# A change to a kernel

A Trainium2 kernel in raw Bass. Each change is traced through the code before it is run; then its result is given, and at the end why.

## The inputs

From the reference program:

~~~python
D_MODEL = 1024
BATCH = 1
SEQ = 512
DEPTH = 2
GRID_W = 64
CTX_LEN = 256
EPS = 1e-6
F_GROUPS = 4
F_GROUP_DIM = D_MODEL // 16
F_WIDTH = F_GROUPS * F_GROUP_DIM
M_HEADS = 4
M_HEAD_DIM = 3 * D_MODEL // 32
M_WIDTH = M_HEADS * M_HEAD_DIM
M_CHUNK = 64
K_CONV = 5
A_HEADS = 4
A_NOPE = 64
A_ROPE = 32
A_V = 3 * D_MODEL // 32
A_WIDTH = A_HEADS * A_V
Q_LORA = D_MODEL // 4
KV_LORA = D_MODEL // 8
Q_BLOCK = 128
ROPE_THETA = 10000.0
MLP_HIDDEN = 4 * D_MODEL
IN_WIDTHS = (F_WIDTH, M_WIDTH, M_WIDTH, M_WIDTH, M_WIDTH, 4 * M_HEADS, Q_LORA, KV_LORA, A_ROPE)
IN_WIDTH = F_WIDTH + 4 * M_WIDTH + 4 * M_HEADS + Q_LORA + KV_LORA + A_ROPE
MIX_WIDTH = F_WIDTH + M_WIDTH + A_WIDTH
HEAD_DIM = 64
A_Q_HEADS = 8
A_KV_HEADS = 2
B_GROUPS = ((128, 1), (512, 4), (2048, 16))
B_HEADS = 4
N_B = len(B_GROUPS)
D_FF = 4 * D_MODEL
A_Q_W = A_Q_HEADS * HEAD_DIM
A_KV_W = A_KV_HEADS * HEAD_DIM
B_W = B_HEADS * HEAD_DIM
IN_W = sum(IN_SIZES)
_drawn_inputs = setup_inputs
def setup_inputs(seed=0):
    out = dict(first_inputs(seed))
    for name, value in second_inputs(seed + 1).items():
        if name != "x":
            out[name + "_2"] = value
    return out
def setup_inputs(seed=0):
    import zlib
    import numpy as np
    out = dict(_drawn_inputs(seed))
    spreads = {}
    factors = {'g_norm1': 8.0,
     'g_norm2': 4.667,
     'g_mlstm': 8.0,
     'g_q_norm': 8.0,
     'g_kv_norm': 8.0,
     'g_final': 3.007,
     'g_mix_2': 4.308,
     'q_norm_a_2': 8.0,
     'k_norm_a_2': 8.0,
     'q_norm_b_2': 8.0,
     'k_norm_b_2': 8.0}
    for name, (base, spread) in spreads.items():
        noise = np.random.default_rng([zlib.crc32(name.encode()), seed]).standard_normal(out[name].shape)
        drawn = base * np.exp(spread * noise) if base else spread * noise
        out[name] = __import__('jax').numpy.asarray(drawn.astype(out[name].dtype))
    for name, factor in factors.items():
        out[name] = (out[name] * factor).astype(out[name].dtype)
    return out
~~~

## The kernel

This version passes the check below. Parts that the changes do not touch are left out, as marked.

~~~python
from contextlib import ExitStack, contextmanager
import concourse.bass as bass
from concourse import mybir
P = 128
D = 1024
KC = D // P
S = 512
C = 256
T_ALL = S + C
NT = S // P
NTC = T_ALL // P
SH, CH = S // 2 + 1, C // 2 + 1
EPS = 1e-6
MH, MD = 4, 96
NOPE, ROPE, AV = 64, 32, 96
# ... lines 16 to 18 left out
TILE = 2048
PAIR_COLS = 1024
HEADW = MH * (2 * P + NOPE + AV)
PCOLS = 128
NEG = -1e30
PB, PG1, PG2, PGQ, PGKV, PBI, PBF, PCONV, PGM = 0, 48, 56, 64, 66, 67, 68, 69, 109
# ... lines 25 to 36 stand in the diff
class Tally:
    def __init__(self, engine, name, per_pass):
# ... lines 39 to 46 left out
    def next(self, key, k=1):
        self.count[key] = self.count.get(key, 0) + k
        return self._value(key)
    def now(self, key, more=0):
# ... lines 51 to 71 left out
def program(nc, io, per_pass):
    with ExitStack() as ctx:
        def sb(name, shape, dt=F32):
            return ctx.enter_context(nc.sbuf_tensor(name, shape, dt))
        def sem(name):
            return ctx.enter_context(nc.semaphore(name))
# ... lines 78 to 83 left out
        w_lo = [sb(f"w_lo{i}", [P, TILE], F32R) for i in range(2)]
        raw = [sb(f"raw{i}", [P, TILE]) for i in range(2)]
        arena = sb("arena", [P, ARENA])
        ident = sb("ident", [P, P])
        ones = sb("ones", [P, P])
# ... lines 89 to 94 stand in the diff
        gain = sb("gain", [P, 2, KC, 2])
        gfin = sb("gfin", [P, KC])
        eps = sb("eps", [P, 1])
        small = sb("small", [P, 80])
        mxg = sb("mxg", [P, 32])
        shift = sb("shift", [P, KC, 4], F32R)
        pp = [ctx.enter_context(nc.psum_tensor(f"pair{i}", [P, PAIR_COLS], F32)) for i in range(4)]
# ... lines 102 to 105 left out
        def area(off, *shape, parts=P):
            n = 1
            for s in shape:
                n *= s
            assert off + n <= ARENA, (off, shape)
            v = arena[0:parts, off:off + n]
            if len(shape) == 2:
                v = v.rearrange("p (a b) -> p a b", b=shape[1])
            if len(shape) == 3:
                v = v.rearrange("p (a b c) -> p a b c", b=shape[1], c=shape[2])
            return v
        raw_in = [sem(f"raw_in{i}") for i in range(2)]
        w_hi_done = sem("w_hi_done")
        w_lo_done = sem("w_lo_done")
# ... lines 120 to 122 left out
        pair_free = [sem(f"pair_free{i}") for i in range(4)]
# ... lines 124 to 126 left out
        own_dve = sem("own_dve")
        own_pool = sem("own_pool")
        const_in = {n: sem(f"const_in_{n}") for n in ("start", "fourier", "mla", "gqa", "dilated", "mask", "prm")}
# ... lines 130 to 135 stand in the diff
        act_dve = sem("act_dve")
# ... lines 137 to 168 left out
        x_in = sem("x_in")
# ... lines 170 to 176 left out
        first_out = sem("first_tile_times_root")
# ... lines 178 to 185 stand in the diff
        max_done = sem("max_reduced")
# ... lines 187 to 196 left out
        dl_masked = sem("dilated_scores_masked")
# ... lines 198 to 209 stand in the diff
        n_t = [area((4 + i) * T_ALL, T_ALL) for i in range(4)]
# ... lines 211 to 400 left out
        def _(sp):
            t = Tally(sp, "sp", per_pass)
# ... lines 403 to 426 stand in the diff
                        sp.wait_ge(w_lo_done, t.next(w_lo_done))
                        sp.dma_start(raw[slot][:], io["wt"][i * 2 + (first + slot)]).then_inc(raw_in[slot], 16)
            def weight_tile(i):
                sp.wait_ge(w_lo_done, t.next(w_lo_done))
                sp.dma_start(raw[i % 2][:], io["wt"][i]).then_inc(raw_in[i % 2], 16)
            def partners(n, qs, qg):
                for i in range(n):
                    sp.wait_ge(rope_gained, t.next(rope_gained))
                    for at in range(0, P, 64):
                        for a, b in ((at, at + 32), (at + 32, at)):
                            sp.dma_start(qs[i][a:a + 32, :], qg[i][b:b + 32, :]).then_inc(rope_partner[i], 16)
            def rotated(first):
# ... lines 439 to 442 left out
                for pr in range(2):
                    for i in range(3 if pr == 0 else 6):
                        if pr or i:
# ... lines 446 to 452 stand in the diff
            for slot in range(2):
                sp.wait_ge(raw_in[slot], 16 * (n_tiles // 2))
            for j in range(KC):
                sp.wait_ge(out_ready, j + 1)
                sp.dma_start(io["out"][:, j, :], x[:, j, 0:S]).then_inc(out_done, 16)
            sp.wait_ge(phase, N_PHASES * 4)
            sp.wait_ge(out_done, 16 * KC)
        @block.tensor
        def _(pe):
            t = Tally(pe, "pe", per_pass)
            pe.sem_inc(tile_used, 2)
            pe.sem_inc(mod_used, MOD_FIRST)
# ... lines 465 to 468 left out
            def barrier():
                pe.drain().then_inc(phase, 1)
                pe.wait_ge(phase, t.next(phase, 4))
                pe.sem_inc(phase_seen, 1)
            def take_pair(p):
                pe.wait_ge(pair_free[p], t.next(pair_free[p]))
            def pair_read(p):
                pe.wait_ge(pair_free[p], t.now(pair_free[p], 1))
            def tile():
                slot = t.tile % 2
                t.tile += 1
                pe.wait_ge(w_lo_done, t.next("w_pe") + 2)
# ... lines 481 to 483 left out
            def feature_job(w, kc, rows, c0, m, width, rhs, n, p, signal, k_wait=None):
# ... lines 485 to 512 left out
            def raw_first_jobs(w, outs, n, spread, places, shift_pair, signals, double=False):
                sum_pair, sums = places[0][0], sum_products(places, double)
                for k in range(KC):
                    pe.wait_ge(x_split, t.next(x_split))
                    his, los = (raw_pieces(t6, th, k, n, spread) for t6, th in ((u6_hi, h_hi), (u6_lo, h_lo)))
                    for c, out in enumerate(outs):
                        for i, (a, r) in enumerate(((w[0], his), (w[0], los), (w[1], his))):
                            for m, (v, lo, hi, _) in enumerate(r):
                                first = k == 0 and i == 0
# ... lines 522 to 544 left out
            def plain_job(p, parts, signal):
                take_pair(p)
                for out, a, b, first, last in parts:
                    mm = pe.matmul(out, a, b, start=first, stop=last)
                if signal is not None:
                    mm.then_inc(signal, 1)
# ... lines 551 to 603 stand in the diff
                pe.wait_ge(fourier_split, t.next(fourier_split))
            def out_proj(kc, rows, n, tiles, per_tile, c_wide, k_wait):
                j = 0
                for _ in range(tiles):
# ... lines 608 to 656 left out
            def fourier(n):
# ... lines 658 to 664 left out
                    first_jobs(w, (pp[0], pp[1]), n, (job_act, tile_used))
# ... lines 666 to 673 stand in the diff
                    tok = slice(i * P, (i + 1) * P)
# ... lines 675 to 690 left out
            def mlstm(n):
                ctx_q = n > S
                barrier()
# ... lines 694 to 713 left out
                barrier()
# ... lines 715 to 726 left out
                for h in range(MH):
# ... lines 728 to 740 left out
                    def scores(j):
                        p = S_PAIR[j]
                        key = slice(258 + j * P, 258 + (j + 1) * P) if j < NT else slice((j - NT) * P, (j - NT + 1) * P)
                        parts = [(pp[p][:, 0:S], co[1][:, key], co[0][:, 258:258 + S], True, True)]
# ... lines 745 to 748 left out
                    for j in range(NTC):
# ... lines 750 to 753 left out
                        for d in range(2):
                            pe.wait_ge(weighted, t.next(weighted))
                            for lo, hi in spans(j, d, ctx_q)[0]:
                                for at in range(lo, hi, P):
                                    i = at // P
                                    col = i * 97 if i < NT else S + (i - NT) * 97
# ... lines 760 to 1037 left out
                def turn(b):
                    pe.wait_ge(dl_max, t.next(dl_max))
                    take_unit(b)
                    for a in range(2):
                        for c in range(NT):
                            mm = pe.transpose(dil_unit(b)[0:2, a, c * P:(c + 1) * P], d_mx[a][:, c, :], ident[:])
                    mm.then_inc(dl_scores, 1)
# ... lines 1045 to 1176 left out
            barrier()
# ... lines 1178 to 1191 left out
            barrier()
        @block.scalar
        def _(act):
# ... lines 1195 to 1198 left out
            def barrier():
                act.drain().then_inc(phase, 1)
                act.wait_ge(phase, t.next(phase, 4))
                act.sem_inc(phase_seen, 1)
            def finish(ins, *signals):
                ins.then_inc(own_act, 1)
                act.wait_ge(own_act, t.next(own_act))
                for s in signals:
                    act.sem_inc(s, 1)
            def split():
                slot = t.tile % 2
                t.tile += 1
                act.wait_ge(raw_in[slot], t.next(raw_in[slot], 16))
                act.wait_ge(tile_used, t.next("split"))
                act.activation(w_hi[slot][:], raw[slot][:], ACT.Copy).then_inc(w_hi_done, 1)
            def job(last=False, ahead=0):
                if last:
                    act.wait_ge(tile_used, t.now("split", 1 - ahead))
                else:
                    act.wait_ge(job_act, t.next(job_act))
            def rsqrt_mean(out, psum, width, p, to=act_dve):
                finish(act.activation(out, psum, ACT.Ln, bias=eps[0:out.shape[0], 0:1], scale=1.0 / width),
                       *([pair_free[p]] if p is not None else []))
                act.activation(out, out, ACT.Exp, scale=-0.5).then_inc(to, 1)
            def exp_table():
                act.preload_act_table_set("natural_log_exp_and_others")
            def load_mod(layer, slots, i, s, slot=None):
                slot = s if slot is None else slot
                act.dma_start(slots[slot].rearrange("p a b -> p (a b)"),
                              io["modw"][i * len(slots) + (layer * MODT + s)]).then_inc(mod_in[slot], 16)
# ... lines 1229 to 1274 stand in the diff
                act.activation(n_sq[j % 2][:, 0:n], x[:, j, 0:n], ACT.Square).then_inc(act_dve if j < KC - 1 else last_sq, 1)
            def shift_high(which):
                act.activation(shift[:, :, 0:2], mod[:, 24 * which:24 * which + 8, :], ACT.Copy).then_inc(act_dve, 1)
# ... lines 1278 to 1288 left out
            def raw_norm(n, which, places, r, ring, first=None, early=None, double=False):
# ... lines 1290 to 1294 left out
                if double:
                    act.activation(n_r[:, 0:S], r[:, 0:S], ACT.Exp, scale=-1.0).then_inc(act_dve, 1)
                    act.activation(first_root, halves(r[:, 0:S]), ACT.Exp, scale=-0.5)
                    act.wait_ge(dve_act, t.next(dve_act))
                    act.activation(n_r[:, 0:S], n_r[:, 0:S], ACT.Ln, bias=eps[:, 0:1], scale=1.0 / D).then_inc(act_dve, 1)
                    act.wait_ge(dve_act, t.next(dve_act))
                act.activation(r[:, 0:n], r[:, 0:n], ACT.Exp, scale=-0.5).then_inc(act_dve, 1)
                if early:
                    early()
                for j in range(KC):
# ... lines 1305 to 1310 left out
                        act.wait_ge(tile_used, t.now("split", 1))
                    for s, (a, b) in enumerate(segments(n)):
                        ins = act.activation(h_hi[:, j, a:b], ring[j % 4][:, a:b], ACT.Identity,
# ... lines 1314 to 1320 stand in the diff
                for j in range(KC):
                    act.wait_ge(dve_act, t.next(dve_act))
                    for s, (a, b) in enumerate(segments(n)):
                        ins = act.activation(h_hi[:, j, a:b], n_t[j % 4][:, a:b], ACT.Identity,
                                             bias=mod[:, 24 * which + j, s:s + 1])
                    ins.then_inc(act_dve, 1)
            def mlp(n, layer):
# ... lines 1328 to 1365 left out
                if layer < 3:
                    act.dma_start(prm[:], io["prm"][layer + 1]).then_inc(const_in["prm"], 16)
# ... lines 1368 to 1377 left out
            def fourier_constants():
                act.dma_start(arena[:, 8 * T_ALL:8 * T_ALL + F_CONST], io["fconst"]).then_inc(const_in["fourier"], 16)
# ... lines 1380 to 1397 left out
            def mlstm(n):
                ctx_q = n > S
                nt = n // P
                barrier()
# ... lines 1402 to 1494 left out
                            act.wait_ge(tile_used, t.now("split", 2))
# ... lines 1496 to 1813 left out
        def _(dve):
            t = Tally(dve, "dve", per_pass)
            dve.sem_inc(w_lo_done, 2)
# ... lines 1817 to 1824 left out
            dve.sem_inc(mod_folded, MOD_RING)
            def barrier():
                dve.drain().then_inc(phase, 1)
                dve.wait_ge(phase, t.next(phase, 4))
                dve.sem_inc(phase_seen, 1)
            def finish(ins, *signals):
                ins.then_inc(own_dve, 1)
                dve.wait_ge(own_dve, t.next(own_dve))
                for s in signals:
                    dve.sem_inc(s, 1)
            def split():
                slot = t.tile % 2
                t.tile += 1
                t.next("split")
                dve.wait_ge(w_hi_done, t.next(w_hi_done))
                dve.tensor_tensor(w_lo[slot][:], raw[slot][:], w_hi[slot][:].bitcast(F32), ALU.subtract)\
                   .then_inc(w_lo_done, 1)
            def job(last=False):
                if last:
                    dve.wait_ge(tile_used, t.now("split", 1))
# ... lines 1845 to 1883 left out
            def add_square(j, n):
                if j == KC - 1:
                    dve.sem_inc(sq_free, 1)
                    return
                heard()
                if j == 0:
                    ins = dve.tensor_copy(n_acc[:, 0:n], n_sq[0][:, 0:n])
                else:
                    ins = dve.tensor_tensor(n_acc[:, 0:n], n_acc[:, 0:n], n_sq[j % 2][:, 0:n], ALU.add)
                finish(ins, sq_free, *([dve_pe] if j == KC - 2 else []))
            def out_proj(n, tiles, per_tile, squares=False):
                j = 0
                for _ in range(tiles):
                    split()
                    for c in range(per_tile):
# ... lines 1899 to 1915 stand in the diff
                for a in range(2):
                    for v in range(vectors):
                        w = mod_ring[s][:, a, :]
                        ins = dve.tensor_tensor_reduce(out=w if v == vectors - 1 else fold_products[:, a, :], in0=w,
                                                       in1=crow[:, v, :], scale=1.0, scalar=0.0, op0=ALU.mult, op1=ALU.add,
                                                       accum_out=ring_sum[:, 2 * s + a, v:v + 1])
                finish(ins, mod_folded)
            def gather(i, vectors):
# ... lines 1924 to 1926 left out
                else:
                    ins = dve.tensor_copy(mod_sum[:, bass.ds(at, 2 * MOD_RING), :],
                                          ring_sum[:, :, 0:1].to_broadcast([P, 2 * MOD_RING, 2]))
                finish(ins)
            def first_mod():
                heard()
# ... lines 1933 to 1969 stand in the diff
                dve.wait_ge(const_in["prm"], t.next("prm", 16))
                set_half(0, PG1, mod_sum, layer == 1)
            def raw_norm(n, which, r, ring, first=None, double=False):
# ... lines 1973 to 2001 left out
            def first_rope():
                shift_sum(2)
                for c, col in enumerate((PKA, PQA)):
                    dve.tensor_tensor(scaled_bias[:, c:c + 1], bias[:, c, 0:1], prm[:, col:col + 1], ALU.mult)
                for c in range(2):
# ... lines 2007 to 2013 stand in the diff
                def scaled(j):
                    if j >= 4:
                        dve.wait_ge(h_ready, t.now(h_ready) - (KC - j + 3))
                    for s, (a, b) in enumerate(segments(n)):
                        ins = dve.scalar_tensor_tensor(ring[j % 4][:, a:b], x[:, j, a:b], gain[:, which, j, s:s + 1],
# ... lines 2019 to 2036 left out
            def mlp(n, layer):
                vectors = 2 if layer == 0 else 1
                def ring_fold(s, i):
                    if layer < 3:
# ... lines 2041 to 2048 stand in the diff
                            first_hidden(n, layer)
# ... lines 2050 to 2079 left out
                group(HID // GRP - 1, True)
# ... lines 2081 to 2091 stand in the diff
                        even, odd = pp[c][:, at:at + m], f_s[:, c, at:at + m]
                        dve.tensor_tensor(f_y[:, c, lo:lo + m], even, odd, ALU.add)
# ... lines 2094 to 2100 left out
            def mlstm(n):
                ctx_q = n > S
                nt = n // P
# ... lines 2104 to 2109 stand in the diff
                for src, dst in ((gx, gf), (gi, gp)):
# ... lines 2111 to 2126 left out
                ins.then_inc(dve_pe, 1)
# ... lines 2128 to 2133 stand in the diff
                    for d in range(2):
# ... lines 2135 to 2154 left out
                    dve.tensor_tensor(hh0[:, 0:nt, :], hh0[:, 0:nt, :],
                                      c_rr[:, 0:nt].unsqueeze(2).to_broadcast([P, nt, MD]), ALU.mult).then_inc(dve_pe, 1)
# ... lines 2157 to 2175 left out
                def silu(a):
                    heard()
                    lo = 0 if a or ctx_q else 258
                    finish(dve.scalar_tensor_tensor(co[a][:, lo:770], co[a][:, lo:770], MD ** -0.5 if a == 0 else 1.0,
# ... lines 2180 to 2185 stand in the diff
                    split()
# ... lines 2187 to 2196 left out
                    if h + 1 < MH:
# ... lines 2198 to 2203 stand in the diff
                        for d in range(2):
# ... lines 2205 to 2220 left out
            def mla(n):
                barrier()
                heard(2)
                dve.tensor_tensor(a_acc[:, 0:n], a_sq[:, 0, 0:n], a_sq[:, 1, 0:n], ALU.add).then_inc(dve_pe, 1)
                R, X = slice(64, 96), slice(96, 128)
                job(last=True)
                dve.wait_ge(const_in["mla"], t.next("mla", 16))
# ... lines 2228 to 2299 left out
                for h in range(2, MH):
# ... lines 2301 to 2306 stand in the diff
                    heard()
# ... lines 2308 to 2310 left out
                           pair_free[2 + h % 2], dve_act)
# ... lines 2312 to 2317 stand in the diff
                        split()
# ... lines 2319 to 2331 left out
            def gqa(layer):
# ... lines 2333 to 2340 left out
                dve.wait_ge(const_in["gqa"], t.next("gqa", 16))
# ... lines 2342 to 2369 left out
            def dilated():
# ... lines 2371 to 2414 left out
                dve.wait_ge(const_in["dilated"], t.next("dilated", 16))
                for pr in range(2):
# ... lines 2417 to 2424 left out
                    if pr == 0:
                        split()
                        dve.wait_ge(const_in["mask"], t.next("mask", 16))
# ... lines 2428 to 2456 left out
            def gates():
# ... lines 2458 to 2472 left out
                for i in range(4):
                    split()
                    for c in range(2):
                        job(last=c == 1)
# ... lines 2477 to 2484 stand in the diff
                if layer:
                    raw_norm(T_ALL, 0, late_r, late_t, first_features)
                    second_half_mod()
# ... lines 2488 to 2500 left out
            barrier()
        @block.gpsimd
        def _(pool):
# ... lines 2504 to 2506 left out
            def barrier():
# ... lines 2508 to 2515 stand in the diff
                    for acc, sq in ((n_acc[:, 0:n], n_sq[j % 2][:, 0:n]), (n_acc2, n_sq2[j % 2]))[:2 if double else 1]:
                        ins = pool.tensor_copy(acc, sq) if j == 0 else pool.tensor_tensor(acc, acc, sq, ALU.add)
# ... lines 2518 to 2533 left out
            def mlstm(n):
                ctx_q = n > S
                barrier()
                pool.memset(va[:, :, :, MD:MD + 1], 1.0)
                barrier()
# ... lines 2539 to 2557 left out
            def mla():
                barrier()
# ... lines 2560 to 2570 left out
                    pool.tensor_tensor(qc[i % 2], qg[i % 2], b_cos, ALU.mult).then_inc(pool_dve, 1)
# ... lines 2572 to 2578 stand in the diff
                mla()
# ... lines 2580 to 2585 left out
            for layer in range(2, 4):
                pool.wait_ge(const_in["gqa"], t.next("gqa", 16))
# ... lines 2588 to 2590 left out
                pool.wait_ge(const_in["dilated"], t.next("dilated", 16))
# ... lines 2592 to 2599 left out
            barrier()
# ... lines 2601 to 2617 left out
def _weights(a):
    import numpy as np
    tiles = []
# ... lines 2621 to 2643 left out
        for at in (fw, fw + mw):
# ... lines 2645 to 2687 left out
def _constants():
# ... lines 2689 to 2700 left out
    parts = []
# ... lines 2702 to 2707 left out
    row, col = np.arange(S) // 64, np.arange(S) % 64
# ... lines 2709 to 2732 left out
def _pack(a):
# ... lines 2734 to 2742 left out
    prm = np.zeros((4, P, PCOLS), f4)
    cv = np.zeros((4, P, KC, 2), f4)
    modw = np.zeros((4 * MODT, P, KC * 256), f4)
    headw = np.zeros((2, P, HEADW), f4)
    for l in range(4):
        first = l < 2
        i = l % 2
        b, w = (a["b_mod"], a["w_mod"]) if first else (a["b_ada_2"], a["w_ada_2"])
        g1, g2 = (a["g_norm1"], a["g_norm2"]) if first else (a["g_mix_2"], a["g_mlp_2"])
        c0, c1 = (a["c"][0], a["c_ctx"]) if first else (a["c_2"][0], a["c_2"][0])
        prm[l, :, PB:PB + 48] = cols(b[i])
        prm[l, :, PG1:PG1 + 8] = cols(g1[i])
# ... lines 2755 to 2763 stand in the diff
            bg = a["b_gates"][i].reshape(2, 2, MH)
            for d in range(2):
                prm[l, 32 * d:32 * d + MH, PBI] = bg[d, 0]
                prm[l, 32 * d:32 * d + MH, PBF] = bg[d, 1]
            prm[l, 0:MD, PCONV:PCONV + 40] = a["conv_qk"][i].reshape(5, 8, MD).transpose(2, 1, 0).reshape(MD, 40)
            prm[l, 0:MD, PGM:PGM + MH] = a["g_mlstm"][i].reshape(MH, MD).T
            parts, ukv = [], a["w_ukv"][i].reshape(P, MH, NOPE + AV)
# ... lines 2771 to 2776 left out
        else:
            prm[l, :, PQA] = np.tile(a["q_norm_a_2"][i][_turned_head()], 2)
            prm[l, :, PKA] = np.tile(a["k_norm_a_2"][i][_turned_head()], 2)
            for g in range(3):
                prm[l, :, PQB + 2 * g] = np.tile(a["q_norm_b_2"][i, g], 2)
                prm[l, :, PQB + 2 * g + 1] = np.tile(a["k_norm_b_2"][i, g], 2)
    out.update(prm=prm, cv=np.ascontiguousarray(cv.transpose(1, 0, 3, 2).reshape(P, -1)), modw=modw, headw=headw)
    return out
_OUT = (P, KC, S)
def build(nc, arrays, per_pass):
    io = {k: nc.dram_tensor(f"in_{k}_dram", v.shape, F32, kind="ExternalInput").ap() for k, v in arrays.items()}
    io["rows"] = nc.dram_tensor("negm_rows_dram", (36, T_ALL), F32, kind="Internal").ap()
    io["crow"] = nc.dram_tensor("crow_dram", (4, D), F32, kind="Internal").ap()
    io["out"] = nc.dram_tensor("out_dram", _OUT, F32, kind="ExternalOutput").ap()
# ... lines 2791 to 2803 left out
~~~

## The check

Each version is built for the chip and then run in the instruction-level simulator with its race detector on. The run must end, and the outputs must be finite and agree with the reference within bounds. A version can fail by a data race, a semaphore race, a deadlock, NaN or inf, wrong values, a read of memory that it has not written, or a refusal by the build. The simulator fills memory that was never written with NaN and refuses most reads of bytes that still belong to an earlier tile.

## Change 1, to the kernel above

~~~diff
--- before.py
+++ after.py
@@ -25,12 +25,13 @@
 PQA, PKA, PQB = 64, 65, 66
 MODT = 24
 MASK_COLS = 2 * 448 + 2 * P
-MOD_FIRST, MOD_RING = 6, 3
-MOD_EARLY, MOD_NORM, MOD_FOLD = 14, 4, 6
+MOD_FIRST, MOD_RING = 4, 3
+MOD_EARLY, MOD_ROWS = 8, 12
 ARENA = 15360
-N_PHASES = 1 + 4 + 3 + 1
+N_PHASES = 1 + 4 + 3
 F32 = mybir.dt.float32
 F32R = mybir.dt.float32r
+BF16 = mybir.dt.bfloat16
 ALU = mybir.AluOpType
 ACT = mybir.ActivationFunctionType
 AX = mybir.AxisListType
@@ -89,6 +90,7 @@
         prm = sb("prm", [P, PCOLS])
         cact = sb("cact", [P, 4, 2, KC])
         crow = sb("crow", [P, 2, D])
+        unread = sb("unread_products", [P, D], BF16)
         mod_sum = sb("mod_sum", [P, 48, 2])
         ring_sum = sb("ring_sum", [P, 2 * MOD_RING, 2])
         mod = sb("mod", [P, 48, 2])
@@ -130,6 +132,8 @@
         mod_in = [sem(f"mod_in{i}") for i in range(MOD_FIRST)]
         mod_used = sem("mod_used")
         cv_in = sem("conditioning_in")
+        late_in = [sem(f"late_mod_in{i}") for i in range(2)]
+        late_folded = sem("late_mod_folded")
         cact_done = sem("cact_done")
         crow_out = sem("crow_to_dram")
         crow_in = sem("crow_spread")
@@ -178,8 +182,6 @@
         gates_in = sem("gates_in_sbuf")
         last_sq = sem("last_square")
         mod_folded = sem("mod_folded")
-        fold_done = sem("first_fold_done")
-        fold_used = sem("first_fold_used")
         rows_in = sem("mod_rows_in_sbuf")
         rows_turned = sem("mod_rows_turned")
         max_scores = sem("max_scores_ready")
@@ -198,12 +200,10 @@
         dl_probs = sem("dilated_probs_in_sbuf")
         dl_used = sem("dilated_probs_used")
         dl_out_free = sem("dilated_outputs_read")
-        mod_first = [area(3 * T_ALL + i * KC * 256, KC, 256) for i in range(5)]
+        mod_first = [area(8 * T_ALL + i * KC * 256, KC, 256) for i in range(MOD_FIRST)]
         mod_ring = [area(12 * T_ALL + i * 2 * D, 2, D) for i in range(MOD_RING)]
         fold_products = area(4 * T_ALL, 2, D)
-        M0 = 3 * T_ALL + 5 * KC * 256
-        rows_first, rows_last = area(M0, 1024, parts=2), area(M0 + 1024, 512, parts=2)
-        fold_first = [area(M0 + 1024 + i * S, 2, 256) for i in range(2)]
+        rows_first = area(8 * T_ALL + MOD_FIRST * KC * 256, 1024, parts=2)
         n_sq = [area(i * T_ALL, T_ALL) for i in range(2)]
         n_acc = area(2 * T_ALL, T_ALL)
         n_r = area(3 * T_ALL, T_ALL)
@@ -403,24 +403,66 @@
             def mod_tile(ti, slot):
                 sp.dma_start(mod_first[slot].rearrange("p a b -> p (a b)"), io["modw"][ti]).then_inc(mod_in[slot], 16)
             sp.dma_start(small[:, 0:64], io["cv"]).then_inc(cv_in, 16)
-            for ti in range(MOD_EARLY):
-                if ti == 3:
-                    sp.dma_start(x[:].rearrange("p a b -> p (a b)"), io["xt"]).then_inc(x_in, 16)
-                if ti >= 3:
-                    sp.wait_ge(mod_used, MOD_FIRST + ti - 2)
-                mod_tile(ti, ti % 3)
+            def mod_tiles(first, end):
+                for ti in range(first, end):
+                    if ti >= MOD_FIRST:
+                        sp.wait_ge(mod_used, ti + 1)
+                    mod_tile(ti, ti % MOD_FIRST)
             n_tiles = io["wt"].shape[0]
-            for slot in range(2):
-                sp.wait_ge(w_lo_done, t.next(w_lo_done))
-                sp.dma_start(raw[slot][:], io["wt"][slot]).then_inc(raw_in[slot], 16)
-            sp.wait_ge(mod_used, MOD_FIRST + 12)
-            mod_tile(14, 2)
-            sp.wait_ge(fold_done, MOD_FOLD - 1)
-            mod_tile(15, 3)
-            sp.wait_ge(fold_done, MOD_FOLD)
-            mod_tile(16, 4)
-            sp.wait_ge(mod_used, MOD_FIRST + 15)
-            mod_tile(17, 2)
+            def first_weights(*tiles):
+                for i in tiles:
+                    sp.wait_ge(w_lo_done, t.next(w_lo_done))
+                    sp.dma_start(raw[i % 2][:], io["wt"][i]).then_inc(raw_in[i % 2], 16)
+            def late_mod(ti, slot):
+                sp.dma_start(raw[slot][:], io["modw"][ti]).then_inc(late_in[slot], 16)
+            mod_tiles(0, MOD_FIRST)
+            sp.dma_start(x[:].rearrange("p a b -> p (a b)"), io["xt"]).then_inc(x_in, 16)
+            mod_tiles(MOD_FIRST, MOD_EARLY)
+            first_weights(0)
+            mod_tiles(MOD_EARLY, MOD_ROWS)
+            first_weights(1)
+            sp.wait_ge(w_lo_done, 0 + 3)
+            late_mod(12, 0)
+            sp.wait_ge(w_lo_done, 1 + 3)
+            late_mod(13, 1)
+            sp.wait_ge(late_folded, 1)
+            first_weights(2)
+            sp.wait_ge(late_folded, 2)
+            first_weights(3)
+            sp.wait_ge(w_lo_done, 2 + 3)
+            late_mod(14, 0)
+            sp.wait_ge(w_lo_done, 3 + 3)
+            late_mod(15, 1)
+            sp.wait_ge(late_folded, 3)
+            first_weights(4)
+            sp.wait_ge(late_folded, 4)
+            first_weights(5)
+            sp.wait_ge(w_lo_done, 4 + 3)
+            late_mod(16, 0)
+            sp.wait_ge(w_lo_done, 5 + 3)
+            late_mod(17, 1)
+            sp.wait_ge(late_folded, 5)
+            first_weights(6)
+            sp.wait_ge(late_folded, 6)
+            late_mod(18, 1)
+            sp.wait_ge(w_lo_done, 6 + 3)
+            late_mod(19, 0)
+            sp.wait_ge(late_folded, 7)
+            first_weights(7)
+            sp.wait_ge(late_folded, 8)
+            first_weights(*range(8, 17))
+            sp.wait_ge(w_lo_done, 15 + 3)
+            late_mod(20, 1)
+            sp.wait_ge(w_lo_done, 16 + 3)
+            late_mod(21, 0)
+            sp.wait_ge(late_folded, 9)
+            late_mod(22, 1)
+            sp.wait_ge(late_folded, 10)
+            late_mod(23, 0)
+            sp.wait_ge(late_folded, 11)
+            first_weights(17)
+            sp.wait_ge(late_folded, 12)
+            first_weights(18, 19)
             def weights(first, n):
                 with t.loop(n // 2, f"tiles{first}") as i:
                     for slot in range(2):
@@ -446,7 +488,7 @@
                             weight_tile(first + 5 + 3 * pr + i)
                         if i >= 3 * pr:
                             partners(2, r_qs, r_qg)
-            weights(2, 100)
+            weights(20, 82)
             for layer in range(2):
                 rotated(100 + 60 * layer)
                 weights(114 + 60 * layer, 48)
@@ -551,53 +593,37 @@
             U, H = (u_hi, u_lo), (h_hi, h_lo)
             def first_mod():
                 pe.wait_ge(dve_pe, t.next(dve_pe))
-                rows = (pp[0], pp[1], pp[0], pp[2])
-                def folded(f):
-                    pe.wait_ge(fold_done, f + 1)
-                    for c in range(2):
-                        for v in range(2):
-                            at = S + (MODT - MOD_FOLD + f) * 4 + c * 2 + v
-                            mm = pe.matmul(pp[3][:, at:at + 1], fold_first[f % 2][:, v, c * P:(c + 1) * P], ones[:, 0:1],
-                                           start=True, stop=True)
-                    mm.then_inc(fold_used, 1)
                 for ti in range(MOD_EARLY):
-                    if ti == 5:
+                    if ti % 4 == 0:
+                        take_pair(ti // 4)
+                    if ti == 6:
                         pe.wait_ge(const_in["start"], 32)
-                    if ti % 4 == 0:
-                        take_pair((0, 1, 0, 2)[ti // 4])
-                    mod_row(ti, ti % 3, rows[ti // 4][0:2, ti % 4 * 256:(ti % 4 + 1) * 256])
-                    if ti in (5, 9):
-                        turn(ti // 4 - 1, rows_first, 8)
-                    if ti in (3, 5, 7, 9, 11, 13):
-                        folded((ti - 3) // 2)
-                turn(2, rows_first, 8)
-                for slot in (3, 4):
-                    t.next(mod_in[slot], 16 * (MOD_FOLD // 2))
-            def mod_row(ti, slot, out):
+                        turn(0)
+                    mod_row(ti, pp[ti // 4][0:2, ti % 4 * 256:(ti % 4 + 1) * 256])
+            def mod_row(ti, out):
+                slot = ti % MOD_FIRST
                 pe.wait_ge(mod_in[slot], t.next(mod_in[slot], 16))
                 for k in range(KC):
                     mm = pe.matmul(out, cact[:, 0, :, k], mod_first[slot][:, k, :], start=(k == 0), stop=(k == KC - 1))
                 mm.then_inc(mod_used, 1)
-            def turn(g, rows, blocks):
+            def turn(g):
                 pe.wait_ge(rows_in, t.next(rows_in))
-                for c in range(blocks):
+                for c in range(8):
                     at = S + 16 * g + 2 * c
-                    mm = pe.transpose(pp[3][:, at:at + 2], rows[:, c * P:(c + 1) * P], ident[0:2, 0:2])
+                    mm = pe.transpose(pp[3][:, at:at + 2], rows_first[:, c * P:(c + 1) * P], ident[0:2, 0:2])
                 mm.then_inc(rows_turned, 1)
             def norm(n):
-                barrier()
                 pe.wait_ge(dve_pe, t.next(dve_pe))
                 plain_job(0, [(pp[0][:, a:b], ones[:], n_acc[:, a:b], True, False) for a, b in segments(n)], None)
                 pe.wait_ge(last_sq, t.next(last_sq))
                 for a, b in segments(n):
                     mm = pe.matmul(pp[0][:, a:b], ones[:], n_sq[1][:, a:b], start=False, stop=True)
                 mm.then_inc(job_act, 1)
+                turn(1)
             def norm_mod():
-                take_pair(3)
-                for ti in range(14, 18):
-                    out = pp[2][0:2, ti % 4 * 256:(ti % 4 + 1) * 256] if ti < 16 else \
-                        pp[3][0:2, (ti - 16) * 256:(ti - 15) * 256]
-                    mod_row(ti, (2, 3, 4, 2)[ti - 14], out)
+                take_pair(2)
+                for ti in range(MOD_EARLY, MOD_ROWS):
+                    mod_row(ti, pp[2][0:2, ti % 4 * 256:(ti % 4 + 1) * 256])
             def h_wait(k):
                 pe.wait_ge(h_ready, t.next(h_ready))
             def fourier_wait(k):
@@ -666,8 +692,7 @@
                 pair_read(0)
                 pair_read(1)
                 if n > S:
-                    turn(3, rows_first, 8)
-                    turn(4, rows_last, 4)
+                    turn(2)
                 pe.wait_ge(const_in["fourier"], t.next("fourier", 16))
                 nt = n // P
                 for i in range(nt):
@@ -1229,46 +1254,25 @@
             def first_mod():
                 act.dma_start(prm[:], io["prm"][0]).then_inc(const_in["prm"], 16)
                 act.wait_ge(cv_in, 16)
-                for f in range(2):
-                    load_mod(0, mod_first, 0, 18 + f, 3 + f)
                 act.activation(cact[:], cvec, ACT.Exp, scale=-1.0).then_inc(act_dve, 1)
-                def more(f):
-                    act.wait_ge(fold_done, f - 1)
-                    load_mod(0, mod_first, 0, 18 + f, 3 + f % 2)
-                def rows(g, p):
-                    act.wait_ge(mod_used, MOD_FIRST + 4 * (g + 1))
-                    act.wait_ge(rows_turned, g)
-                    finish(act.activation(rows_first, pp[p][0:2, :], ACT.Copy), pair_free[p], rows_in)
-                more(2)
                 act.wait_ge(cact_done, 1)
                 for at in (0, 2):
                     act.dma_start(io["crow"][at:at + 2].rearrange("v (p k) -> p v k", k=KC), cact[:, at])\
                        .then_inc(crow_out, 16)
-                square(0, T_ALL)
-                square(1, T_ALL)
-                rows(0, 0)
-                more(3)
-                square(2, T_ALL)
-                square(3, T_ALL)
-                rows(1, 1)
-                square(4, T_ALL)
-                square(5, T_ALL)
-                more(4)
-                square(6, T_ALL)
-                square(7, T_ALL)
-                more(5)
-                rows(2, 0)
+                mod_rows(0, 0)
+                for j in range(KC):
+                    square(j, T_ALL)
+                mod_rows(1, 1)
+            def mod_rows(g, p):
+                act.wait_ge(mod_used, MOD_FIRST + 4 * (g + 1))
+                if g:
+                    act.wait_ge(rows_turned, g)
+                finish(act.activation(rows_first, pp[p][0:2, :], ACT.Copy), pair_free[p], rows_in)
             def spread_conditioning(slot, row):
                 act.dma_start(crow[:, slot, :], io["crow"][row:row + 1].to_broadcast([P, D])).then_inc(crow_in, 16)
             def late_rows():
-                act.wait_ge(mod_used, MOD_FIRST + 18)
+                mod_rows(2, 2)
                 fourier_constants()
-                act.wait_ge(crow_out, 32)
-                spread_conditioning(0, 0)
-                spread_conditioning(1, 1)
-                act.wait_ge(rows_turned, 3)
-                finish(act.activation(rows_first, pp[2][0:2, :], ACT.Copy), pair_free[2], rows_in)
-                finish(act.activation(rows_last, pp[3][0:2, 0:S], ACT.Copy), pair_free[3], rows_in)
             def square(j, n):
                 act.wait_ge(x_done, t.next(x_done))
                 act.wait_ge(sq_free, t.next(sq_free))
@@ -1314,7 +1318,9 @@
                                              bias=mod[:, 24 * which + j, s:s + 1])
                     ins.then_inc(act_dve, 1)
             def norm(n, which):
-                barrier()
+                act.wait_ge(crow_out, 32)
+                spread_conditioning(0, 0)
+                spread_conditioning(1, 1)
                 job()
                 finish(act.activation(n_r[:, 0:n], pp[0][:, 0:n], ACT.Ln, bias=eps[:, 0:1], scale=1.0 / D), pair_free[0])
                 act.activation(n_r[:, 0:n], n_r[:, 0:n], ACT.Exp, scale=-0.5).then_inc(act_dve, 1)
@@ -1899,17 +1905,16 @@
                         job(last=c == per_tile - 1)
                         residual(j, n, j % 2, 0, squares)
                         j += 1
-            def fold(s, w, sums):
-                dve.wait_ge(mod_in[s], t.next(mod_in[s], 16))
+            def late_fold(ti, slot):
+                dve.wait_ge(late_in[slot], t.next(late_in[slot], 16))
                 dve.sem_inc(phase_seen, 1)
-                for k in range(KC):
+                for a in range(2):
+                    w = raw[slot][:, a * D:(a + 1) * D]
                     for v in range(2):
-                        out, c = sums[:, v, :], cact[:, 0, v, k:k + 1]
-                        if k == 0:
-                            ins = dve.tensor_scalar(out, w[:, k, :], c, None, ALU.mult)
-                        else:
-                            ins = dve.scalar_tensor_tensor(out, w[:, k, :], c, out, ALU.mult, ALU.add)
-                    finish(ins, *([fold_done] if k == KC - 1 else []))
+                        ins = dve.tensor_tensor_reduce(out=w if v else unread[:], in0=w, in1=crow[:, v, :], scale=1.0,
+                                                       scalar=0.0, op0=ALU.mult, op1=ALU.add,
+                                                       accum_out=mod_sum[:, 2 * ti + a, v:v + 1])
+                finish(ins, late_folded)
             def row_fold(s, vectors):
                 dve.wait_ge(mod_in[s], t.next(mod_in[s], 16))
                 dve.sem_inc(phase_seen, 1)
@@ -1933,37 +1938,31 @@
                 finish(dve.tensor_scalar(cact[:], cact[:], 1.0, None, ALU.add))
                 finish(dve.reciprocal(cact[:], cact[:]))
                 finish(dve.tensor_tensor(cact[:], cact[:], cvec, ALU.mult), dve_pe, cact_done)
-                def first_fold(f):
-                    if f >= 2:
-                        dve.wait_ge(fold_used, f - 1)
-                    fold(3 + f % 2, mod_first[3 + f % 2], fold_first[f % 2])
-                first_fold(0)
                 dve.wait_ge(x_in, 16)
                 dve.sem_inc(x_done, KC)
-                first_fold(1)
-                for j in range(4):
+                for j in range(KC):
                     add_square(j, T_ALL)
-                first_fold(2)
-                first_fold(3)
-                for j in range(4, KC):
-                    add_square(j, T_ALL)
-                first_fold(4)
-                first_fold(5)
-                for s, k in ((0, 5), (1, 5), (2, 6)):
-                    t.next(mod_in[s], 16 * k)
+                for s in range(MOD_RING):
+                    t.next(mod_in[s], 16 * (MOD_ROWS // MOD_FIRST))
+                split()
                 dve.wait_ge(const_in["prm"], t.next("prm", 16))
-                dve.wait_ge(rows_turned, 3)
-                set_half(0, PG1, first_sum)
-            first_sum = pp[3][:, S:S + 96].rearrange("p (a b) -> p a b", b=2)
-            def set_half(which, col, sums, final=False):
+                dve.wait_ge(rows_turned, 2)
+                bias_added(0, 16, first_sum)
+                scale_gain(0, PG1)
+            first_sum = pp[3][:, S:S + 48].rearrange("p (a b) -> p a b", b=2)
+            def bias_added(lo, hi, sums):
+                finish(dve.tensor_tensor(mod[:, lo:hi, :], sums[:, lo:hi, :],
+                                         prm[:, PB + lo:PB + hi].unsqueeze(2).to_broadcast([P, hi - lo, 2]), ALU.add))
+            def scale_gain(which, col, final=False):
                 at = 24 * which
-                finish(dve.tensor_tensor(mod[:, at:at + 24, :], sums[:, at:at + 24, :],
-                                         prm[:, PB + at:PB + at + 24].unsqueeze(2).to_broadcast([P, 24, 2]), ALU.add))
                 ins = dve.scalar_tensor_tensor(gain[:, which], mod[:, at + 8:at + 16, :], 1.0,
                                                prm[:, col:col + 8].unsqueeze(2).to_broadcast([P, 8, 2]), ALU.add, ALU.mult)
                 if final:
                     finish(ins)
                     dve.tensor_tensor(gain[:, which], gain[:, which], gfin[:].unsqueeze(2).to_broadcast([P, 8, 2]), ALU.mult)
+            def set_half(which, col, sums, final=False):
+                bias_added(24 * which, 24 * which + 24, sums)
+                scale_gain(which, col, final)
             def second_half_mod():
                 set_half(1, PG2, mod_sum)
             def next_half_mod(layer):
@@ -2007,7 +2006,6 @@
                     job(last=c == 1)
                     dve.tensor_tensor(late_y[c], bank(c), late_r[:, 0:S], ALU.mult).then_inc(first_out, 1)
             def norm(n, which):
-                barrier()
                 heard()
                 chunks(n, which, n_r, n_t, None)
             def chunks(n, which, r, ring, first):
@@ -2041,8 +2039,8 @@
                         row_fold(s, vectors)
                         if s == MOD_RING - 1:
                             gather(i, vectors)
-                if layer < 2:
-                    dve.wait_ge(crow_in, t.next(crow_in, 16 * vectors))
+                if layer == 1:
+                    dve.wait_ge(crow_in, t.next(crow_in, 16))
                 def group(i, last, first=False):
                     for half in range(2):
                         if first and half == 0:
@@ -2081,11 +2079,12 @@
             def fourier(n):
                 if n > S:
                     split()
-                    dve.wait_ge(rows_turned, 5)
-                    dve.wait_ge(fold_used, MOD_FOLD)
-                    set_half(1, PG2, first_sum)
-                if n > S:
+                    dve.wait_ge(crow_in, t.next(crow_in, 32))
+                    late_fold(12, 0)
+                    dve.wait_ge(rows_turned, 3)
+                    bias_added(16, 24, first_sum)
                     values_read(NTC)
+                    late_fold(13, 1)
                 for c in range(2):
                     heard()
                     for lo, hi, at, m in ((0, S, 0, SH), (S, T_ALL, SH, CH))[:2 if n > S else 1]:
@@ -2104,6 +2103,9 @@
                 barrier()
                 split()
                 dve.memset(gones, 1.0)
+                if n > S:
+                    late_fold(14, 0)
+                    late_fold(15, 1)
                 heard(2)
                 finish(dve.scalar_tensor_tensor(gx, gx, 0.0, ga, ALU.min, ALU.subtract))
                 F, B_ = slice(0, 32), slice(32, 36)
@@ -2128,6 +2130,8 @@
                 job()
                 dve.tensor_copy(ac.rearrange("p a b -> p (a b)"), pp[0][:, 0:NTC * 36]).then_inc(pair_free[0], 1)
                 barrier()
+                if n > S:
+                    late_fold(16, 0)
                 dve.wait_ge(pool_dve, t.next(pool_dve))
                 def normalise(h):
                     groups = [(0, NT, 0)] + ([(NT, NTC, S)] if ctx_q else [])
@@ -2180,6 +2184,8 @@
                                                     ce[a][:, lo:770], ALU.mult, ALU.mult),
                            dve_pe, *([dve_act, dve_pool] if a else []))
                 split()
+                if n > S:
+                    late_fold(17, 1)
                 heard(2)
                 for h in range(MH):
                     convolve(h, 0)
@@ -2198,6 +2204,9 @@
                         heard()
                     if h:
                         output(h - 1)
+                    elif n > S:
+                        late_fold(18, 1)
+                        late_fold(19, 0)
                     for j in range(NTC):
                         job()
                         dve.wait_ge(pv_done, t.next(pv_done))
@@ -2301,6 +2310,10 @@
                     ins = dve.tensor_scalar(a_shift[h][:, 0:n], pp[2][0:MH, 0:n], -1.0, None, ALU.mult)
                 t.next(mla_shift)
                 finish(ins, pair_free[2], mla_shift)
+                if n > S:
+                    late_fold(20, 1)
+                    late_fold(21, 0)
+                    late_fold(22, 1)
                 for h in range(MH):
                     if h == MH - 1:
                         split()
@@ -2312,6 +2325,9 @@
                     heard()
                     at = head_slot(h)
                     finish(dve.tensor_tensor(u_lo[0:96, at, 0:n], a_y[:, 0:n], U32[0:96, at, 0:n], ALU.subtract), mla_y)
+                    if n > S and h == 0:
+                        late_fold(23, 0)
+                        second_half_mod()
                 j = 0
                 for i in range(2):
                     if i:
@@ -2477,8 +2493,6 @@
                         raw_residual(2 * i + c, S, (2 * i + c + 2) % 4, 16, 1, S, True)
             barrier()
             first_mod()
-            dve.wait_ge(const_in["start"], 32)
-            split()
             norm(T_ALL, 0)
             for layer in range(2):
                 n = T_ALL if layer == 0 else S
@@ -2508,8 +2522,6 @@
                 pool.drain().then_inc(phase, 1)
                 pool.wait_ge(phase, t.next(phase, 4))
                 pool.sem_inc(phase_seen, 1)
-            def norm(n):
-                barrier()
             def add_squares(n, double=False):
                 for j in range(KC - 1):
                     pool.wait_ge(act_pool, t.next(act_pool))
@@ -2572,7 +2584,6 @@
             pool.memset(ones[:], 1.0)
             pool.memset(eps[:], EPS)
             barrier()
-            norm(T_ALL)
             for layer in range(2):
                 n = T_ALL if layer == 0 else S
                 mlstm(n)
@@ -2755,9 +2766,10 @@
         prm[l, :, PG2 if first else PG2:(PG2) + 8] = cols(g2[i])
         cv[l, :, :, 0], cv[l, :, :, 1] = cols(c0), cols(c1)
         if l == 0:
-            modw[:MODT] = w[i].reshape(KC, P, MODT, 256).transpose(2, 1, 0, 3).reshape(MODT, P, -1)
-        else:
-            modw[l * MODT:(l + 1) * MODT] = w[i].reshape(KC, P, MODT, 2, P).transpose(2, 4, 3, 1, 0).reshape(MODT, P, -1)
+            modw[:MOD_ROWS] = w[i].reshape(KC, P, MODT, 256).transpose(2, 1, 0, 3).reshape(MODT, P, -1)[:MOD_ROWS]
+        by_row = w[i].reshape(KC, P, MODT, 2, P).transpose(2, 4, 3, 1, 0).reshape(MODT, P, -1)
+        first_row = MOD_ROWS if l == 0 else 0
+        modw[l * MODT + first_row:(l + 1) * MODT] = by_row[first_row:]
         if first:
             prm[l, :, PGQ:PGQ + 2] = cols(a["g_q_norm"][i])
             prm[l, :, PGKV] = a["g_kv_norm"][i]
~~~

### Trace

1. Hunks in order.
   - Constants: `MOD_FIRST` 4, `MOD_EARLY` 8, `MOD_ROWS` 12, `N_PHASES` 8.
   - New `unread` [P, D] BF16, and semaphores `late_in`, `late_folded`. `fold_done` and `fold_used` go.
   - Arena: `mod_first` has 4 slots at 8*T_ALL. `rows_first` follows. `rows_last` and `fold_first` go.
   - SP: 12 row tiles, and weight tiles 0 to 19 interleaved with `late_mod` 12 to 23 through `raw`.
   - PE: rows in pp[0], pp[1], pp[2]. `turn(g)` writes pp[3] from column 512. The norm barrier goes.
   - ACT: `mod_rows(g, p)`, with the `crow` loads moved into `norm`. The barrier goes.
   - DVE: `late_fold`, `bias_added`, `scale_gain`, twelve fold calls, and the move of `split()` into `first_mod`.
   - Pool: `norm` goes.
   - Host: `modw` tiles 12 to 23 of layer 0 take the by-row layout.

2. Arena. T_ALL is 768. `mod_first` spans 6144 to 14336 and `rows_first` spans 14336 to 15360, exactly ARENA. `n_sq`, `n_acc`, `n_r` and `n_t` end at 6144. Could the norm now overwrite a modulation tile without its barrier? The ranges are disjoint, so no.

3. Barrier count. PE, ACT, DVE and Pool each lose one norm barrier, and SP waits for `N_PHASES * 4` = 32 instead of 36. These agree.

4. Row tiles. `mod_used` starts at 4. SP tile 4 waits for 5 (tile 0 consumed), tile 8 waits for 9, and tile 11 waits for 12 (tile 7 consumed). Each slot gets three DMAs, 48 in all, with one in flight. DVE advances `mod_in` by 16 * (12 // 4) = 48 for slots 0 to 2. That matches.

5. Row groups. ACT waits for `mod_used` 8, 12 and 16. `turn(0)` runs in PE tile 6, after row tile 3, so ACT can meet 8 first. For g = 1, ACT waits for `rows_turned` 1, given by `turn(0)`. PE issues `turn(1)` after the norm sum, and ACT writes group 1 after its squares, which that sum needs anyway. No cycle. For g = 2, `rows_turned` 2 and `mod_used` 16 both come before `turn(2)`.

6. PSUM. `turn` writes pp[3] bank 7, and DVE reads columns 0:16 of `first_sum` after `rows_turned` 2. `turn(2)` follows the first jobs, which need h, which needs the `gain` computed after that read. The last eight are read after `rows_turned` 3. Can a later user of pp[3] overwrite them first? pp[3] is no longer taken, but the earlier version also released it from ACT before its turns were read. Lines 675 to 690 are left out. DVE's read still stands ahead of `values_read`.

7. `const_in["start"]` on DVE is removed. PE waits for 32 before `turn(0)`, and DVE waits for `rows_turned` 2, so the load is ordered through PE.

8. Conditioning. ACT waits for `crow_out` 32, then loads both slots, and DVE waits for `crow_in` 32 before fold 12. In the MLP only layer 1 still waits, for 16. Layer 0's 32 has moved to fourier, so the count is kept.

9. Weight stream. `w_lo_done` starts at 2, and split k brings it to k + 3.
   - First trips: `late_mod(12, 0)` waits for 3 and `late_mod(13, 1)` for 4. Tiles 2 and 3 wait for `late_folded` 1 and 2.
   - Middle: tile 6 enters slot 0 after fold 16, 18 enters slot 1 after fold 17, 19 waits for split 6 (9), and tile 7 waits for fold 18.
   - Last: 20 waits for split 15, 21 for split 16. 22 and 23 follow folds 20 and 21. Tile 17 (slot 1) follows fold 22, and tiles 18 and 19 follow fold 23.

   Each reuse of `raw` has its reader closed. `weights(20, 82)` ends at 102, as `weights(2, 100)` did. `late_in` is separate from `raw_in`, with one DMA per slot in flight.

10. Could DVE wait on a fold whose tile needs a later split? Fold 12 needs split 0, and fold 13 needs split 1 at the head of `fourier`; both hold. Fold 15 needs split 3, but the printed splits up to there are 0, 1 and the one in `mlstm`. If none lay between, SP would stop at `w_lo_done` 6. Lines 2094 to 2100, the rest of `fourier`, are left out, and `out_proj` calls `split()` per tile. A fourier output projection of 256 by 1024 is exactly one [128, 2048] tile, which would make the `mlstm` split number 3. Folds 16 and 17 need splits 4 and 5, and fold 19 needs split 6. The intervening lines are left out too, and one split in each gap would agree. No printed line contradicts the schedule.

11. Split 0 moved. DVE now splits before waiting for `rows_turned` 2. Tile 0 is issued once mod tiles 4 to 7 are issued, needing PE only through tile 3, and does not need DVE past this point. No cycle is visible.

12. `late_fold` arithmetic. By-row data is [column, 2, p, k], and `crow` is written as `(p k)`. Both halves write `mod_sum[:, 2 * ti + a, v]`, giving columns 24 to 47, which `second_half_mod` reads after fold 23. The v = 0 instruction reads `w` before v = 1 overwrites it in place, as `row_fold` does. All operands are in SBUF from partition 0.

13. `unread` is written at a = 0 and again at a = 1 with no semaphore between. Is that a race? Nothing reads it. The Trainium skill on the Vector engine says its queue is strict FIFO and that the DRAIN does not cover a read after write. It names no hazard for two writes. `row_fold` keeps a separate region per a, so a detector that flags same-engine writes remains a risk. The sums go to fp32 `accum_out`, so BF16 touches only the discarded products. A builder objection to that dtype is possible but not shown.

14. Space grows by 2 KiB for `unread`. The total cannot be formed from the printed buffers.

15. `second_half_mod` now runs in `mla` after head 0. Its `prm` is reloaded only in the MLP. `bias_added(16, 24)` precedes fourier's remaining work, so the residual gate is ready. An ACT reader of `mod[:, 24:]` placed earlier would be among left-out lines.

16. Weighing. Every printed count closes. The riskiest new access is a late modulation DMA into `raw[slot]`. It is closed by `sp.wait_ge(w_lo_done, k + 3)`, or for 18, 22 and 23 by `sp.wait_ge(late_folded, ...)`, before it and `sp.wait_ge(late_folded, ...)` before the next weight. What remains is a deadlock from hidden split positions or an objection to `unread`. The forecast is that the version passes.

Verdict before the run: it passes the check (chance of passing: 66 in 100).

### Result

The version failed with a data race.

~~~text
RaceCondition: Single-core race (core 0)
READ(gain) without proper synchronization with prior op WRITE(gain) which is DVE instruction #13, but this READ is only synchronized with DVE instructions through #12.
Prior Instruction I-16410 : DVE TensorScalarPtr wait:S[own_dve]>=11 out=[dt.float32@gain_set:[[32, 128], [1, 16]]] in=[dt.float32@mod_set+16:[[96, 128], [1, 16]], 1, dt.float32@prm_set+48:[[128, 128], [1, 8], [0, 2]]] op0=AluOpType.add reverse0=False op1=AluOpType.mult reverse1=False apply_transpose=False is_tensor_scalar_addr=False is_scalar_tensor_tensor=True is_tensor_tensor_scan=False negate_second_output=False 
Current Instruction I-16412 : DVE TensorScalarPtr wait:S[act_dve]>=9 out=[dt.float32@arena_set+3072:[[15360, 128], [1, 512]]] in=[dt.float32@x_set:[[6144, 128], [1, 512]], dt.float32@gain_set:[[32, 128], [1, 1]], dt.float32@arena_set+2304:[[15360, 128], [1, 512]]] op0=AluOpType.mult reverse0=False op1=AluOpType.mult reverse1=False apply_transpose=False is_tensor_scalar_addr=False is_scalar_tensor_tensor=True is_tensor_tensor_scan=False negate_second_output=False 
~~~

## Trying a fix

The reader, I-16412, is the first multiply of `chunks`: it writes arena+3072, which is 4 * 768 or `n_t[0]`, and reads `gain`. Its `act_dve` >= 9 counts the conditioning Exp, seven squares and the norm's Exp; all are ACT's. The writer, I-16410, is the multiply in `scale_gain`; its `own_dve` >= 11 closes `bias_added`, not itself. Without `final`, `scale_gain` signals nothing. The removed `barrier()` in DVE's `norm` had drained the engine between the two.

A repair must make DVE wait for its own write. Calling `finish(ins)` unconditionally in `scale_gain` does so for every caller and needs no four-engine barrier.

`late_fold` has a similar gap, noted in step 13: both halves write `unread` with no wait between. A `finish` after the first half orders them.

~~~diff
--- before.py
+++ after.py
@@ -1915,4 +1915,6 @@
                                                        scalar=0.0, op0=ALU.mult, op1=ALU.add,
                                                        accum_out=mod_sum[:, 2 * ti + a, v:v + 1])
+                    if a == 0:
+                        finish(ins)
                 finish(ins, late_folded)
             def row_fold(s, vectors):
@@ -1958,6 +1960,6 @@
                 ins = dve.scalar_tensor_tensor(gain[:, which], mod[:, at + 8:at + 16, :], 1.0,
                                                prm[:, col:col + 8].unsqueeze(2).to_broadcast([P, 8, 2]), ALU.add, ALU.mult)
+                finish(ins)
                 if final:
-                    finish(ins)
                     dve.tensor_tensor(gain[:, which], gain[:, which], gfin[:].unsqueeze(2).to_broadcast([P, 8, 2]), ALU.mult)
             def set_half(which, col, sums, final=False):
~~~

The `own_dve` wait now stands between the `gain` write and `chunks`, and another between the two writes of `unread`. Each `finish` advances the count and its wait together, so no total elsewhere changes and no space is added. The wait is on DVE's own earlier instruction and cannot close a cycle. What remains is what the first fault may have hidden: the positions of unprinted splits against the `late_mod` schedule, and the new readers after the removed barrier. Passing is more likely than not. Chance of passing: 70 in 100.

The patched version passed the check.

The run confirms that the ordered `gain` write removes the race and that nothing else stops the check; the patched version was not run on a chip. No run tested the `unread` hunk alone. `finish` cures the fault, but also makes `second_half_mod` wait in `mla`. "for every caller" is false: with `final`, the `gfin` multiply still follows unsignalled. What orders it before its reader stands in lines left out, and the check reported no race there.

## Why change 1 failed

The rule comes from the message: a DVE read must be synchronized with the DVE write it uses, and neither a wait on an earlier DVE instruction nor a wait on an ACT count whose increment is not ordered after that write supplies it. Before the change, `dve.drain()` in the `barrier()` of `norm` protected the bare write.

A chip can meet the hazard too. The Trainium skill's Vector engine page measures a `[P,1]` scalar read stale from the preceding DVE op with no semaphore, and says that the pipeline flush after each DVE op, which it calls DRAIN, does not make the read safe. No intervening DVE compute op is printed here. The unrelated ACT wait may hide the hazard in time, but does not order the `gain` write; this was not run on a chip.

The trace in hindsight. The count in step 3 is right, but the step missed the fault. It treated the removed barrier as a number, "each lose one norm barrier", and closed on 32 against 36. It did not ask what `dve.drain()` had ordered. Step 2 asked about the missing barrier for arena ranges alone, and step 11 followed the moved `split()` for a cycle alone. The printed `scale_gain` without `finish`, `norm` without `barrier()`, and the read in `scaled(j)` showed the race before the run.

The PSUM order in step 6 needs only the read in `bias_added`, which `finish` closes. Step 16 was wrong to say that what remained was hidden split positions and `unread`: the unordered `gain` read remained as well.

Step 13 found that `unread` is written for a = 0 and a = 1 with no wait, then left it as a risk. The runs do not show the checker's answer: the `gain` race came first, and the patched version waits after the first half. The recounted values in steps 4 and 9 hold.

To carry over. When a change removes a barrier that contains an engine drain, list that engine's last writes without a completion wait and find the first read or overwrite of each afterwards on any engine, same-engine pointer scalars included. Then look for a wait that orders it after the write. Matching the barrier total proves none of those orders.
